# A change to a kernel

A Trainium2 kernel in raw Bass. Each change is traced through the code before it is run; then its result is given, and at the end why.

## The inputs

From the reference program:

~~~python
D_MODEL = 1024
BATCH = 1
SEQ = 256
DEPTH = 2
CONV_CH = 512
N_HEADS = 8
HEAD_DIM = 64
ATTN_CH = N_HEADS * HEAD_DIM
D_MIX = CONV_CH + ATTN_CH
D_IN = 2 * CONV_CH + 3 * ATTN_CH
CONV_K = 31
GRID_W = 64
WIN_R = 8
WIN_C = 16
Q_CB = 16
N_CB = GRID_W // Q_CB
BAND_C = Q_CB + WIN_C
D_FF = 2816
N_EXPERTS = 8
TOP_K = 2
D_FF_EXPERT = 3584
MOE_BLK = 128
N_DENSE = (DEPTH + 1) // 2
N_MOE = DEPTH // 2
D_PLE = 256
LN_EPS = 1e-5
DEEPNORM_ALPHA = (2.0 * DEPTH) ** 0.25
DEEPNORM_BETA = (8.0 * DEPTH) ** -0.25
CTX_LEN = 256
ATT_HEADS = 8
ATT_KV_HEADS = 2
ATT_HEAD_DIM = 64
ATT_WIDTH = ATT_HEADS * ATT_HEAD_DIM
KV_WIDTH = ATT_KV_HEADS * ATT_HEAD_DIM
WINDOW = 128
BLOCK = 128
ROPE_BASE = 10000.0
M_HEADS = 4
M_HEAD_DIM = 128
M_WIDTH = M_HEADS * M_HEAD_DIM
CONV_K_2 = 5
CHUNK = 128
N_DIR = 2
MIX_WIDTH = ATT_WIDTH + M_WIDTH
EPS = 1e-6
IN_COLS = 2 * ATT_WIDTH + 2 * KV_WIDTH + 5 * M_WIDTH + 2 * N_DIR * M_HEADS
_drawn_inputs = setup_inputs
def setup_inputs(seed=0):
    out = dict(first_inputs(seed))
    for name, value in second_inputs(seed + 1).items():
        if name != "x":
            out[name + "_2"] = value
    return out
def setup_inputs(seed=0):
    import zlib
    import numpy as np
    out = dict(_drawn_inputs(seed))
    spreads = {}
    factors = {'b_in': 4.811,
     'conv_b': 4.771,
     'conv_ln_g': 8.0,
     'conv_ln_b': 8.0,
     'rpb': 8.0,
     'ple_gate_b': 8.0,
     'b_ada_2': 5.401,
     'norm_g_2': 8.0,
     'conv_b_2': 176.654,
     'sink_2': 8.0,
     'head_g_2': 8.0,
     'final_g_2': 23.657}
    for name, (base, spread) in spreads.items():
        noise = np.random.default_rng([zlib.crc32(name.encode()), seed]).standard_normal(out[name].shape)
        drawn = base * np.exp(spread * noise) if base else spread * noise
        out[name] = __import__('jax').numpy.asarray(drawn.astype(out[name].dtype))
    for name, factor in factors.items():
        out[name] = (out[name] * factor).astype(out[name].dtype)
    return out
~~~

## The kernel

This version passes the check below. Parts that the changes do not touch are left out, as marked.

~~~python
from contextlib import ExitStack
import numpy as np
import concourse.bass as bass
from concourse import mybir
F32 = mybir.dt.float32
ALU = mybir.AluOpType
ACT = mybir.ActivationFunctionType
AX = mybir.AxisListType
P = 128
T = 256
TT = T // P
D = 1024
KC = D // P
DEPTH = 2
CONV_CH = 512
CC = CONV_CH // P
CONV_K = 31
PAD1 = CONV_K // 2
HEADS = 8
DH = 64
GRID_W = 64
ROWS = T // GRID_W
WIN_C = 16
D_FF = 2816
EXPERTS = 8
TOP_K = 2
D_FFE = 3584
D_PLE = 256
ALPHA = (2.0 * DEPTH) ** 0.25
M_HEADS = 4
M_DH = 128
CONV_K2 = 5
PAD2 = CONV_K2 // 2
SEG2 = T + 2 * PAD2
WINDOW = 128
NEG = -1e30
# ... lines 37 to 43 stand in the diff
UP_PAIRS = GATE_PAIRS + GROUPS_DENSE
UNITS_IN = 10
UNITS_ADA = 3 * D // GW
UNITS_OUT = D // GW
ADA_EARLY = 4
UNITS_IN2 = ["aq", "aq", "ak", "vg", "az", "az", "mk", "mk", "mq", "mq", "mv", "mv", "mz", "mz", "mo", "mo"]
CHUNKS2 = [4, 5, 6, 7, 0, 1, 2, 3]
UNITS_BEFORE_FFN = UNITS_IN + UNITS_ADA + UNITS_OUT + 1 + UNITS_OUT
FIRST_UP = UNITS_BEFORE_FFN - UNITS_OUT
FIRST_DOWN = FIRST_UP + 2 * UP_PAIRS
MOE_START = 2 * UNITS_BEFORE_FFN - UNITS_OUT + 3 * GROUPS_DENSE
MOE_UNITS = 3 * GROUPS_EXPERT
BIG, LITTLE, COL = 96, 32, 32
PAIRS = 3
SEL = PAIRS * (BIG + LITTLE) + LITTLE
STEPS = PAIRS * GROUPS_EXPERT
CTX_STEP = 4
CELLS = GROUPS_EXPERT
MOE_END = MOE_START + EXPERTS * MOE_UNITS + UNITS_OUT
EARLY_GATES = 2
GATE_CELLS = [3, 7]
GATES = -1
UNITS = MOE_END + DEPTH * (len(UNITS_IN2) + UNITS_OUT)
assert STEPS == 3 * CELLS
NORMS = ["in", "conv0", "ln1_0", "ln2_0", "conv1", "ln1_1", "ln2_1", "rms0", "rms1", "final"]
OUTS = [n for n in NORMS if not n.startswith("conv")]
def moe_order():
    for j in range(EARLY_GATES):
        yield GATES, j
    for n in range(STEPS + 1):
        c, i = divmod(n, 3)
        if n < STEPS:
            for k in range(2):
                for r in (1 + n // GROUPS_EXPERT, 5 + n // GROUPS_EXPERT):
                    yield r, 3 * (n % GROUPS_EXPERT) + k
        if i == 0:
            if c:
                yield 4, 3 * (c - 1) + 2
            if c < CELLS:
                yield 0, 3 * c
                yield 0, 3 * c + 1
        elif i == 1:
            yield 4, 3 * c
            yield 4, 3 * c + 1
            yield 0, 3 * c + 2
        if n:
            for r in (1 + (n - 1) // GROUPS_EXPERT, 5 + (n - 1) // GROUPS_EXPERT):
                yield r, 3 * ((n - 1) % GROUPS_EXPERT) + 2
        if i == 0 and c in GATE_CELLS:
            yield GATES, EARLY_GATES + GATE_CELLS.index(c)
def ring_places():
    places, had = [], {}
    for n in range(UNITS):
# ... lines 97 to 103 stand in the diff
        had[slot] = (count + 1, n)
        places.append((slot, count + 1, last))
    return places
class Columns:
    def __init__(self):
        self.at, self.n = {}, 0
    def add(self, name, n):
        self.at[name] = (self.n, n)
        self.n += n
    def __call__(self, name, j=0, n=1):
        a = self.at[name][0] + j
        return slice(a, a + n)
    def all(self, name):
        a, n = self.at[name]
        return slice(a, a + n)
def param_columns():
    c = Columns()
    c.add("ln_in_g", KC), c.add("ln_in_b", KC)
    for l in range(DEPTH):
        for name, n in (("b_a", CC), ("b_g", CC), ("b_q", CC), ("b_k", CC), ("conv_w", CC * CONV_K),
                        ("conv_b", CC), ("conv_ln_g", CC), ("conv_ln_b", CC), ("b_out", KC), ("ln1_g", KC),
                        ("ln1_b", KC), ("ple_gate_b", KC), ("ln2_g", KC), ("ln2_b", KC), ("b_v", CONV_CH),
                        ("b_ada", 3 * KC), ("norm_g", KC), ("conv_w2", 2 * M_HEADS * CONV_K2),
                        ("conv_b2", 2 * M_HEADS), ("gate_b", 4 * M_HEADS), ("sink", HEADS), ("head_g", M_HEADS)):
            c.add(f"{name}{l}", n)
    c.add("w_router", KC * EXPERTS)
    c.add("final_g", KC)
    c.add("cond", KC * 2)
    return c
def const_columns():
    c = Columns()
    for name, n in (("ones", P), ("ident", P), ("zeros", P), ("tri_f", P), ("eps5", 1), ("eps6", 1), ("one", 1), ("fold", COL),
                    ("tri_b", P), ("mask_f", P), ("mask_b", P), ("rot", P), ("cos", T), ("sin", T), ("win_mask", TT * 2 * T), ("slot", BIG), ("capacity", EXPERTS), ("bases", EXPERTS),
                    ("nbr_mask", TT * T), ("before", EXPERTS * EXPERTS)):
        c.add(name, n)
    c.early = c.at["eps5"][0] + 3 + COL
    return c
PC, CN = param_columns(), const_columns()
def build(nc, weights, params, consts, x_t, ctx_t, p_t, rel, out):
    with ExitStack() as ctx:
# ... lines 144 to 149 stand in the diff
        small = sb("small", [P, 400])
        crowded = ctx.enter_context(nc.sbuf_tensor("crowded", [P, EXPERTS + 1], mybir.dt.int32))
        WORK = 31190
        work = sb("work", [P, WORK])
        ps = ctx.enter_context(nc.psum_tensor("ps", [P, 8, 512], F32))
        def carver(space, limit):
            at = [0]
            def carve(*shape):
                n = int(np.prod(shape))
                v = space[:, at[0]:at[0] + n]
                at[0] += n
                assert at[0] <= limit, at[0]
                names = "abcd"[:len(shape)]
                if len(shape) > 1:
                    v = v.rearrange(f"p ({' '.join(names)}) -> p {' '.join(names)}",
                                    **{k: s for k, s in zip(names[1:], shape[1:])})
                return v
            return carve
        cut = carver(small, 400)
        mod = cut(DEPTH, 3 * KC, 2)
        coef = cut(KC, 2)
        bq_s = cut(DEPTH, CC)
        nsink = cut(DEPTH, HEADS)
        rmax, rsum, rinv = cut(4, 2), cut(4, 2), cut(4, 2)
        esink = cut(4, 2)
        logits, gexp = cut(TT, 8), cut(TT, 8)
        gmax, gsum = cut(TT, 8), cut(TT, 1)
        rank_t = cut(TT, 8)
        gi, gf, lf, labs = cut(4, 8), cut(4, 8), cut(4, 8), cut(4, 8)
        cut = carver(work, WORK)
        cen, sq = cut(KC, T), cut(KC, T)
        res, mix1, ple = cut(KC, T), cut(KC, T), cut(KC, T)
        h_tok = cut(TT, D)
        glu, conv_acc = cut(CC, T + 2 * PAD1), cut(CC, T)
        q1, k1, v1 = cut(CC, T), cut(CC, T), cut(TT, CONV_CH)
        relb = cut(TT, HEADS, T)
        prob1, pt1 = cut(3, TT, T), cut(2, TT, T)
        p_sb = cut(DEPTH, 2, T)
        act_sb, silu_sb = cut(2, 2, T), cut(2, 2, T)
        cond_row = cut(2, T)
        std1, rstd1, sig_sb = cut(T), cut(T), cut(2, T)
        cond_s = cut(KC, 32)
# ... lines 192 to 197 stand in the diff
        wsum = work[:, 0:4096]
        xsum = [mix1[:, 2 * i:2 * i + 2, :].rearrange("p a (b c) -> p (a b) c", c=H) for i in range(4)]
        snap = [work[:, PROB + 1024 * i:PROB + 1024 * i + 1024] for i in range(2)]
        quarters = [h_tok[:, i, :].rearrange("p (a b c) -> p a b c", a=4, b=2) for i in range(2)]
        act_q = [work[:, GLU + 512 * i:GLU + 512 * i + 512] for i in range(GROUPS_DENSE - 1)]
        act_q.append(work[:, PROB + 2048:PROB + 2560])
        tsum = [act_sb[:, i].rearrange("p a b -> p (a b)") for i in range(2)]
        cut = carver(relb.rearrange("p a b c -> p (a b c)"), TT * HEADS * T)
        xg, little_y = cut(KC, SEL), cut(512)
        little_s, little_at = cut(2, COL), cut(2, COL)
        y_sb = p_sb.rearrange("p a b c -> p (a b c)")
        cut = carver(h_tok.rearrange("p a b -> p (a b)"), TT * D)
        pair_s, pair_a, pair_at, little_part = cut(2, GW), cut(2, GW), cut(2, GW), cut(512)
        cut = carver(work[:, GLU + 2 * UC:PROB - TT * HEADS * T], 1144)
        sel, gate_row = cut(TT, SEL), cut(T)
        cut = carver(work[:, TAIL:], WORK - TAIL)
        sel_g, gate_diag = cut(TT, (PAIRS + 1) * P), cut(TT, P)
        sel_t = sel_g.rearrange("p a b -> p (a b)").rearrange("p (a b) -> p a b", b=T)
        by_expert, by_rank, spread = cut(6, EXPERTS), cut(6, EXPERTS), cut(6, EXPERTS, EXPERTS)
        place_of, one_hot, over, late_gate = cut(EXPERTS), cut(EXPERTS, EXPERTS), cut(EXPERTS), cut(TT, EXPERTS)
        over_any = cut(1)
        slot_of, gate, counts = by_expert[:, 0:2], by_expert[:, 2:4], by_expert[:, 5]
        cut = carver(work, WORK)
        xn = cut(2, KC, T).rearrange("p e c t -> p c e t")
        cqk = cut(2 * M_HEADS, 2 * T)
        sq2 = cqk
        aq, ak = cut(CC, 2 * T), cut(2 * T)
        aq_at = 8192
        azs, mzs = cut(CC, 2 * T), cut(M_HEADS, 2 * T)
        mix2 = [azs[:, c, :] for c in range(CC)] + [work[:, 2 * T * h:2 * T * h + 2 * T] for h in range(M_HEADS)]
        sq_last = mix1
        pre_at = 4096 * 2 + 2048 + 512 + 2048 * 2
        pre = cut(2 * M_HEADS, 2, SEG2)
        vtok = cut(4, P)
        mv = cut(4, M_HEADS, M_DH + 1)
        mos, hs = cut(4, M_HEADS * M_DH), cut(4, M_HEADS * M_DH)
        state = cut(2 * M_HEADS, M_DH + 1)
        first_wqk, first_wqk_t, first_kw = cut(M_HEADS, P), cut(M_HEADS, P), cut(M_HEADS, P)
        std2, rstd2 = cut(2 * T), cut(2 * T)
        rope_t = std2[:, 0:T]
        prob2_flat = hs.rearrange("p a b -> p (a b)")
        pt2_flat = mos.rearrange("p a b -> p (a b)")
        last_inter_s = cut(M_HEADS, M_DH + 1)
        cs_b, cs_t, cum_a = cut(4, 8), cut(4, 8), cut(4, 8)
        m_run, m_end, m_row, nm_row, c_max, a_max = (cut(8) for _ in range(6))
        ex, wt_pair = cut(4, 8), cut(2, 4, 8)
        den, rms_s, rms_i = cut(M_HEADS), cut(4 * M_HEADS), cut(4 * M_HEADS)
        cut = carver(work[:, pre_at:pre_at + 8 * 2 * SEG2], 8 * 2 * SEG2)
        amask, decay = cut(8, P), cut(8, P)
        num, first_inter_s = cut(M_HEADS, M_DH + 1), cut(M_HEADS, M_DH + 1)
        cut = carver(work[:, aq_at:aq_at + 2560], 2560)
        k_tok, last_wqk_t = cut(4, M_HEADS * P), cut(M_HEADS, P)
        last_wqk, last_kw = (v.rearrange("p (a b) -> p a b", b=P) for v in (std2, rstd2))
        wqk, wqk_t, kw = (first_wqk, last_wqk), (first_wqk_t, last_wqk_t), (first_kw, last_kw)
        inter_s = (first_inter_s, last_inter_s)
        names = """weights_used ones_loaded x_loaded params_loaded late_loaded rel_loaded rel_ready out_stored
            norm_src res_summed sq_summed norm_centered norm_squared norm_std norm_scaled norm_out norm_out_a coef_out
            cond_ready cond_row prep_done glu_gate glu_out qk_out v_out mod_out xo_half x_half conv_mixed
            nbr_scored nbr_max nbr_exp nbr_prob nbr_turned nbr_out
            mix_biased mix_added ple_copied ple_gate ple_out ple_added logits_out gate_exp chosen_out places_out
            crowded_out h_turned ffn_silu ffn_act res_added
            wsum_out down_sums_read tsum_out snap_out quarter_out down_read
            order_out res_ready moe_sel moe_sel_g xg_a xg_d selt_out grow_out
            pair_silu pair_act pair_at_out pair_y_a pair_y_d scattered
            first_silu first_weighted first_act first_added little_copied little_silu little_act little_added
            late_gates late_row late_row_out late_h late_silu late_weighted late_act late_down late_added
            pre_copied vg_out mv_copied aqk_copied azs_out mzs_out mos_out conv2_acc cqk_out rope_out
            lf_abs lf_ln lf_out cum_out row_masked stats_out stats_exp decay_out
            qk_weighted qk_turned keys_turned keys_weighted inter_scaled state_out mh_num mh_out
            mz_copied mo_copied
            mh_sumsq mh_std mh_normed mh_mixed
            att_scored att_max att_exp att_prob att_turned att_out x_added
            ctx_squared ctx_std ctx_scaled ctx_copied
            pad_zeroed dve_order""".split()
        s = {n: ctx.enter_context(nc.semaphore(n)) for n in names}
        weights_in = [ctx.enter_context(nc.semaphore(f"weights_in{i}")) for i in range(MOE_SLOTS)]
        late_in = [ctx.enter_context(nc.semaphore(f"late_in{i}")) for i in range(3)]
        bank_full = [ctx.enter_context(nc.semaphore(f"bank_full{i}")) for i in range(8)]
        block = ctx.enter_context(nc.Block())
        N_LATE = 3
        RING = ring_places()
# ... lines 279 to 333 left out
        for l in range(DEPTH):
# ... lines 335 to 338 left out
        @block.tensor
        def _(eng):
# ... lines 341 to 351 left out
            def next_unit(beside=False):
                slot, count, _ = RING[unit_no[0]]
                unit_no[0] += 1
                eng.wait_ge(weights_in[slot], 16 * count)
# ... lines 356 to 358 left out
                return slot_view(slot)
# ... lines 360 to 365 left out
            def spin(n):
                for _ in range(n):
                    mm(ps[:, 7, :], ones, con[:, 0:512], True, True)
            def norm(name, src, chunks, n, centred=True, bank=0):
                if centred:
                    norm_mean(name, src, chunks, n, bank)
                norm_var(name, chunks, n, centred, bank)
            def norm_mean(name, src, chunks, n, bank=0):
                o = fill(("mean", name), bank, (s["norm_centered"], before(name) + chunks))
                for c in range(chunks):
                    if normk(name) > 1:
                        eng.wait_ge(*source(name, c))
                    last = mm(o[:, 0:n], ones, src[:, c, 0:n], c == 0, c == chunks - 1)
# ... lines 379 to 414 left out
            def features(w, col, o, src, n, kc=KC, wide=GW):
                for c in range(kc):
                    if kc == KC:
                        chunk_ready(c)
                    last = mm(o, w[:, c * wide + col:c * wide + col + P], src[:, c, 0:n], c == 0, c == kc - 1)
                return last
            def tokens(w, cols, o, src, tile):
                for c in range(KC):
                    last = mm(o, src[:, c, tile * P:tile * P + P], w[:, c * GW:c * GW + cols],
# ... lines 424 to 482 left out
            def block1_attention(l, filler):
                eng.wait_ge(s["qk_out"], CC * (l + 1))
                eng.wait_ge(s["v_out"], 2 * (l + 1))
                for i in range(HEADS + 3):
                    next(filler, None)
                    if i < HEADS:
                        b, p0 = 2 + i % 2, DH * (i % 2)
                        o = fill(("s", l, i), b, (s["nbr_scored"], HEADS * l + i + 1))
                        for t in range(TT):
                            last = mm(o[:, t * T:(t + 1) * T], q1[p0:p0 + DH, i // 2, t * P:t * P + P],
                                      k1[p0:p0 + DH, i // 2, :], True, True)
                        last.then_inc(bank_full[b], 1)
                    if 2 <= i < HEADS + 2:
                        h = i - 2
                        b = 4 + h % 2
                        eng.wait_ge(s["nbr_prob"], HEADS * l + h + 1)
                        o = fill(("pt", l, h), b, (s["nbr_turned"], HEADS * l + h + 1))
# ... lines 500 to 504 left out
                    if i >= 3:
                        h = i - 3
                        eng.wait_ge(s["nbr_turned"], HEADS * l + h + 1)
# ... lines 508 to 523 left out
            def ple_products(l):
                eng.wait_ge(s["late_loaded"], 16 * N_LATE)
# ... lines 526 to 535 left out
            def router_beside_embedding():
                products = ple_products(1)
                for _ in range(KC):
# ... lines 539 to 567 left out
            def moe():
# ... lines 569 to 714 left out
                for n in range(STEPS + 1):
# ... lines 716 to 725 left out
                    elif i == 1:
# ... lines 727 to 743 left out
                with eng.If(is_over != 0):
                    for r in readers:
                        eng.wait_ge(*r)
                    with eng.Fori(0, EXPERTS - 1) as it:
# ... lines 748 to 750 left out
                        for g in range(G):
                            for k in range(2):
                                eng.wait_ge(late_in[k], 16 * G * it + 16 * (g + 1))
                                for half in range(2):
                                    for c in range(KC):
                                        at = c * GW + half * P
                                        last = eng.matmul(ps[:, 4 + half, k * T:k * T + T], extra[k][:, at:at + P],
# ... lines 758 to 763 left out
                            for k in range(2):
                                for f in range(KC):
                                    at = k * D + f * P
                                    last = eng.matmul(ps[:, f // 2, (f % 2) * T:(f % 2) * T + T], extra[2][:, at:at + P],
# ... lines 768 to 856 left out
            def first_tile(l, w, c, o, n, e=None):
                for k in range(KC):
# ... lines 859 to 862 left out
                    src = xn_of(k, n) if e is None else xn[:, k, e, :]
                    at = k * GW + (c % 2) * P
                    last = mm(o[:, 0:n] if n == T else halves(o), w[:, at:at + P], src, k == 0, k == KC - 1)
# ... lines 866 to 893 left out
            def block2_first(l, units=None):
# ... lines 895 to 912 left out
                for c in range(CC + 1):
                    b = 4 + c % 4
                    eng.wait_ge(s["aqk_copied"], 5 * l + c + 1)
                    src = aq[:, c, 0:T] if c < CC else ak[:, 0:T]
                    o = fill(("rope", l, c), b, (s["rope_out"], 5 * l + c + 1))
                    mm(o[:, 0:T], con[:, CN.all("rot")], src, True, True).then_inc(bank_full[b], 1)
# ... lines 919 to 984 left out
            def block2_attention(l):
# ... lines 986 to 988 left out
                for n in range(att_rounds(l)):
# ... lines 990 to 999 left out
                    if n < len(items):
                        _, i, qt = items[n]
# ... lines 1002 to 1005 left out
                        for half in range(2):
                            p0 = DH * half
                            o = fill(("as",) + items[n] + (half,), 3 + half, read_by)
                            mm(o[:, cols], aq[p0:p0 + DH, i, qt * P:qt * P + P], ak[p0:p0 + DH, keys], True, True)\
                                .then_inc(bank_full[3 + half], 1)
                    if 3 <= n < len(items) + 3:
                        _, i, qt = items[n - 3]
# ... lines 1013 to 1028 left out
            def attention_beside_projections(l):
# ... lines 1030 to 1032 left out
                for n in range(rounds):
                    now[0] = n
                    next(attention)
                    for _ in range(share(n, rounds, total)):
# ... lines 1037 to 1134 left out
            def mlstm_beside_projections(l):
# ... lines 1136 to 1139 left out
                for _ in range(SCAN_START[l]):
                    next(rest)
                for n in range(SCAN_YIELDS):
                    now[0] = n
                    next(scan)
                    for _ in range(share(n, SCAN_YIELDS, total)):
# ... lines 1146 to 1156 left out
                n = 2 * T if l == 0 else T
                for k in range(CC * half, CC * half + CC):
                    last = mm(o[:, 0:n], w[:, k * GW + (c % 2) * P:k * GW + (c % 2) * P + P], mix2[k][:, 0:n],
                              k % (CC if alone else KC) == 0, (k + 1) % (CC if alone else KC) == 0)
                return last
            def block2_out_start(l):
                eng.wait_ge(s["att_out"], CC * (l + 1))
                started = []
                for c in range(4):
                    if c % 2 == 0:
                        w = next_unit(beside=l == 1)
                        if l == 0 and c == 2:
                            release[0] = False
                    o = fill(("xo", l, c), 4 + c, (s["x_added"], KC * l + c + 1))
                    out_half(l, w, c, o, 0)
                    started.append((w, o))
                return started
            def block2_out(l, started):
                eng.wait_ge(s["mh_mixed"], 4 if l == 0 else 6)
                for c, (w, o) in enumerate(started):
                    if l == 0 and c == 2:
                        release[0] = True
                    out_half(l, w, c, o, 1).then_inc(bank_full[4 + c], 1)
                for c in range(4, KC):
                    if l:
                        w = late_units[c // 2 - 2]
                    elif c % 2 == 0:
                        w = next_unit()
                    o = fill(("xo", l, c), c, (s["x_added"], KC * l + c + 1))
                    if l == 0:
                        out_half(l, w, c, o, 0)
                    out_half(l, w, c, o, 1).then_inc(bank_full[c], 1)
            eng.wait_ge(s["ones_loaded"], 16)
            spin(2)
            eng.wait_ge(s["x_loaded"], 16)
            norm("in", xc, KC, T)
            spin(3)
            for l in range(DEPTH):
                block1_projection(l)
                filler = conditions(l)
                for _ in range(3):
                    next(filler)
                block1_attention(l, filler)
                for _ in filler:
                    pass
                block1_out(l)
                norm_mean_summed(l)
                norm_var(f"ln1_{l}", KC, T, True)
                if l == 0:
                    for _ in ple_products(l):
                        pass
                    ffn()
                    norm_beside_conditions()
                else:
                    router_beside_embedding()
                    turn_tokens()
                    places()
                    moe()
            units = norms_beside_context()
            for l in range(DEPTH):
                if l:
                    norm_var_summed("rms1", KC - 2)
                    context_var()
                block2_first(l, None if l else units)
                attention_beside_projections(l)
                mlstm_beside_projections(l)
                started = block2_out_start(l)
                mlstm_turn(l)
                block2_out(l, started)
            norm_var_summed("final", (KC - 2) * 2)
            assert unit_no[0] == UNITS, (unit_no[0], UNITS)
        def tile(eng, *key):
            b, n = placed[key]
            eng.wait_ge(bank_full[b], n)
            return ps[:, b, :]
        @block.sync
        def _(eng):
# ... lines 1234 to 1239 stand in the diff
                    eng.wait_ge(s["weights_used"], before + 1)
                eng.dma_start(slot_view(slot), weights[unit]).then_inc(weights_in[slot], 16)
            for n in range(MOE_START):
                load(n, n)
                if n == SLOTS - 1:
# ... lines 1245 to 1250 stand in the diff
            eng.wait_ge(s["order_out"], 1)
            base = {}
            for m in range(EARLY_GATES, len(order)):
                rank, unit = order[m]
                if rank == GATES:
                    load(MOE_START + m, MOE_END - UNITS_OUT + unit)
                else:
                    if rank not in base:
                        base[rank] = eng.value_load(crowded[0:1, rank:rank + 1], min_val=0,
                                                    max_val=(EXPERTS - 1) * MOE_UNITS)
                    load(MOE_START + m, base[rank] + (MOE_START + unit))
            for n in range(MOE_END, UNITS):
                load(n, n)
            for c in range(0, KC, 2):
# ... lines 1265 to 1280 stand in the diff
                norm_squares(name, chunks, n, centred, src)
                norm_std(name, chunks, n, centred)
            def norm_squares(name, chunks, n, centred=True, src=None):
                to, a = squares(name, centred), cen if centred else src
                for c in range(chunks):
                    if centred:
                        eng.wait_ge(s["norm_centered"], before(name) + c + 1)
                    else:
                        eng.wait_ge(*source(name, c))
                    eng.activation(to[:, c, 0:n], a[:, c, 0:n], ACT.Square).then_inc(s["norm_squared"], 1)
            def norm_std(name, chunks, n, centred=True):
                o, eps = (std1, "eps5") if centred else (std2, "eps6")
                v = tile(eng, "var", name)
                eng.activation(o[:, 0:n], v[:, 0:n], ACT.Sqrt, bias=con[:, CN(eps)], scale=1.0 / (chunks * P))\
                    .then_inc(s["norm_std"], 1)
            def condition_row(l, u):
                o = tile(eng, "row", l, u)
                eng.activation(cond_row[:, u % 2, :], o[:, 0:GW], ACT.Copy).then_inc(s["cond_row"], 1)
            def conditions(l):
                for u in range(l * ADA_EARLY, UNITS_ADA):
                    condition_row(l, u)
                    yield
            def context_squares():
                eng.wait_ge(s["late_loaded"], 16 * N_LATE)
                for c in range(KC):
                    eng.activation(xn[:, c, 1, :], xc[:, c, T:2 * T], ACT.Square).then_inc(s["ctx_squared"], 1)
            def context_std():
                v = tile(eng, "ctx_var")
                eng.activation(std1, v[:, 0:T], ACT.Sqrt, bias=con[:, CN("eps6")], scale=1.0 / D)\
                    .then_inc(s["ctx_std"], 1)
            def norms_beside_context():
                def copy(c):
                    o = tile(eng, "ctx", c)
                    if c < CC:
                        ins = eng.activation(aq[:, c, T:2 * T], o[:, 0:T], ACT.Copy, scale=DH ** -0.5)
                    else:
                        ins = eng.activation(ak[:, T:2 * T], o[:, 0:T], ACT.Copy)
                    ins.then_inc(s["ctx_copied"], 1)
                norm_squares("ln2_1", KC, T)
                copy(0)
                norm_std("ln2_1", KC, T)
                copy(1)
                norm_squares("rms0", KC, T, centred=False, src=xc)
                copy(2)
                norm_std("rms0", KC, T, centred=False)
                copy(3)
                copy(4)
            def modulate(l):
                eng.wait_ge(s["coef_out"], l + 1)
                for c in range(KC):
                    eng.wait_ge(s["ctx_scaled"], KC * l + c + 1)
                    v = xn[:, c, 1, :]
                    eng.activation(v, v, ACT.Identity, bias=mod[:, l, c, 1:2], scale=coef[:, c, 1:2])\
                        .then_inc(s["norm_out_a"], 1)
            def block1_projection(l):
                for j in range(CC):
                    o = tile(eng, "glu", l, j)
                    if CC * l + j >= 2:
                        eng.wait_ge(s["glu_out"], CC * l + j - 1)
                    eng.activation(sig_sb[:, j % 2, :], o[:, T:2 * T], ACT.Sigmoid, bias=par[:, PC(f"b_g{l}", j)])\
                        .then_inc(s["glu_gate"], 1)
                for j in range(CC):
                    o = tile(eng, "qk", l, j)
                    eng.activation(q1[:, j, :], o[:, 0:T], ACT.Identity, bias=bq_s[:, l, j:j + 1], scale=DH ** -0.5)
                    eng.activation(k1[:, j, :], o[:, T:2 * T], ACT.Identity, bias=par[:, PC(f"b_k{l}", j)])\
                        .then_inc(s["qk_out"], 1)
            def conv_silu(l):
                for j in range(CC):
                    eng.wait_ge(s["norm_scaled"], before(f"conv{l}") + j + 1)
                    eng.activation(mix1[:, j, :], cen[:, j, :], ACT.Silu, bias=par[:, PC(f"conv_ln_b{l}", j)],
                                   scale=par[:, PC(f"conv_ln_g{l}", j)]).then_inc(s["conv_mixed"], 1)
            def block1_attention(l, filler):
                for i in range(HEADS + 4):
                    next(filler, None)
                    if 3 <= i < HEADS + 3:
                        o = tile(eng, "pt", l, i - 3)
                        eng.activation(pt1[:, (i - 3) % 2].rearrange("p a b -> p (a b)"), o, ACT.Copy)\
                            .then_inc(s["nbr_turned"], 1)
                    if i < HEADS:
                        k = HEADS * l + i + 1
# ... lines 1361 to 1379 left out
            def ple_gate(l, c, src, to):
                if KC * l + c >= 2 and not (l and c in (2, 3)):
                    eng.wait_ge(s["ple_out"], KC * l + c - 1)
                eng.activation(to, src, ACT.Sigmoid, bias=par[:, PC(f"ple_gate_b{l}", c)])\
# ... lines 1384 to 1396 left out
            def moe():
# ... lines 1398 to 1410 left out
                for n in range(STEPS + 1):
# ... lines 1412 to 1424 left out
                    elif i == 1:
                        o = tile(eng, "little_h", c)
                        eng.activation(little_part, o, ACT.Copy).then_inc(s["little_copied"], 1)
                    elif i == 2:
# ... lines 1429 to 1436 left out
                    elif n == CTX_STEP + 2:
                        context_std()
                    elif n == CTX_STEP + 4:
# ... lines 1440 to 1443 left out
                with eng.If(is_over != 0):
                    with eng.Fori(0, EXPERTS - 1) as it:
# ... lines 1446 to 1449 left out
                        for g in range(G):
                            eng.wait_ge(s["late_down"], G * it + (g + 1))
                            for k in range(3):
                                eng.dma_start(extra[k], weights[base + (MOE_START + 3 * g + k)]).then_inc(late_in[k], 16)
# ... lines 1454 to 1547 left out
            def block2_attention(l):
                items = att_pairs(l)
                for n in range(att_rounds(l)):
# ... lines 1551 to 1559 left out
                    if n < len(items):
                        _, i, qt = items[n]
# ... lines 1562 to 1564 left out
                        for half in range(2):
# ... lines 1566 to 1568 left out
                            src = pr if qt < TT else tile(eng, "as", *items[n], half)[:, 0:w]
                            eng.activation(esink[:, k % 4, half:half + 1], par[:, PC(f"sink{l}", i + CC * half)],
                                           ACT.Exp, bias=bias)
                            eng.activation(pr, src, ACT.Exp, bias=bias, accum_out=rsum[:, k % 4, half:half + 1])\
# ... lines 1573 to 1662 left out
            for l in range(DEPTH):
# ... lines 1664 to 1666 left out
                for _ in range(3):
# ... lines 1668 to 1670 left out
                for _ in filler:
# ... lines 1672 to 1687 left out
            for l in range(DEPTH):
                if l:
                    norm_squares("rms1", KC, 2 * T, centred=False, src=xc)
# ... lines 1691 to 1699 left out
            norm("final", KC, T, centred=False, src=xc)
        @block.vector
        def _(eng):
# ... lines 1703 to 1710 left out
            def norm(name, src, chunks, n, gain, centred=True, dst=None, beside=None):
                k, base = normk(name), before(name)
                if centred:
                    o = tile(eng, "mean", name)
                    for c in range(chunks):
                        eng.scalar_tensor_tensor(out=cen[:, c, :], in0=o[:, 0:n], scalar=-1.0 / (chunks * P),
                                                 in1=src[:, c, 0:n], op0=ALU.mult, op1=ALU.add)\
                            .then_inc(s["norm_centered"], 1)
                    a, std, rstd = cen, std1, rstd1
                else:
                    a, std, rstd = src, std2, rstd2
# ... lines 1722 to 1757 left out
            def conv(l):
                taps, last = [0] * CC, [0] * CC
                def step(*chunks):
                    for j in chunks:
# ... lines 1762 to 1764 left out
                        src = glu[:, j, tap:tap + T]
                        if tap == 0:
                            eng.wait_ge(s["glu_out"], CC * l + j + 1)
                            ins = eng.tensor_scalar(conv_acc[:, j, :], src, w, par[:, PC(f"conv_b{l}", j)],
                                                    ALU.mult, ALU.add)
                        else:
                            eng.wait_ge(s["dve_order"], last[j])
                            ins = eng.scalar_tensor_tensor(out=conv_acc[:, j, :], in0=src, scalar=w,
# ... lines 1773 to 1795 left out
            def masked_bias(l, t):
                mask = con[:, CN("nbr_mask", t * T, T)].unsqueeze(1).broadcast_to([P, HEADS, T])
                eng.wait_ge(s["rel_loaded"], 16 * ROWS * (l + 1))
                eng.tensor_tensor(relb[:, t], relb[:, t], mask, ALU.add).then_inc(s["rel_ready"], 1)
# ... lines 1800 to 1814 left out
            def block1_attention(l):
                eng.wait_ge(s["rel_ready"], TT * (l + 1))
                for i in range(HEADS + 2):
                    if i >= 2:
                        h = i - 2
                        eng.wait_ge(s["nbr_exp"], 2 * (HEADS * l + h + 1))
# ... lines 1821 to 1825 left out
                    if i < HEADS:
                        k = HEADS * l + i + 1
# ... lines 1828 to 1831 left out
                        eng.tensor_tensor(pr, o.rearrange("p (a b) -> p a b", b=T), relb[:, :, i, :], ALU.add)\
                            .then_inc(s["nbr_scored"], 1)
                        eng.wait_ge(s["nbr_scored"], k)
# ... lines 1835 to 1882 left out
            def by_tokens():
# ... lines 1884 to 1892 left out
                link(eng.tensor_tensor(one_hot, place_of.unsqueeze(1).broadcast_to([P, 8, 8]),
                                       con[:, CN("slot", 0, 8)].unsqueeze(2).broadcast_to([P, 8, 8]), ALU.is_equal))
# ... lines 1895 to 1898 left out
            def choose():
                iota = con[:, CN.all("slot")]
# ... lines 1901 to 1932 left out
            def moe():
# ... lines 1934 to 1963 left out
                for n in range(STEPS + 1):
# ... lines 1965 to 1987 left out
                    elif i == 1:
# ... lines 1989 to 2050 left out
            def ffn():
# ... lines 2052 to 2066 left out
                def unit(number):
                    slot, count, _ = RING[number]
                    eng.wait_ge(weights_in[slot], 16 * count)
                    return slot_view(slot)
# ... lines 2071 to 2223 left out
            def conv2(l):
                for k in range(0, 2 * M_HEADS, 2):
# ... lines 2226 to 2229 left out
                    for tap in range(CONV_K2):
                        for c in (c2, c2 + 1):
                            w = par[:, PC(f"conv_w2{l}", c * CONV_K2 + tap)]
                            src = pre[:, c, 0:sg, tap:tap + T]
                            acc = cqk[:, c, 0:sg * T].rearrange("p (a b) -> p a b", b=T)
                            if tap == 0:
                                conv_before[c] = None
                                ins = eng.tensor_scalar(acc, src, w, None, ALU.mult)
                            else:
                                eng.wait_ge(s["dve_order"], conv_before[c])
                                ins = eng.scalar_tensor_tensor(out=acc, in0=src, scalar=w, in1=acc,
# ... lines 2241 to 2387 left out
            def block2_attention(l):
# ... lines 2389 to 2392 left out
                for n in range(att_rounds(l)):
# ... lines 2394 to 2404 left out
                    if n < len(items):
                        _, i, qt = items[n]
# ... lines 2407 to 2431 left out
            def attention_beside_conv(l):
                attention, conv = block2_attention(l), conv2(l)
                waiting = next(conv)
                for n in range(att_rounds(l)):
                    next(attention)
                    for _ in range(2):
                        if waiting is not None and (waiting[0] == "more" or finished[waiting] + 2 <= n):
                            waiting = next(conv, None)
                for _ in conv:
# ... lines 2441 to 2470 left out
            def prepare():
                eng.wait_ge(s["params_loaded"], 16)
                for l in range(DEPTH):
# ... lines 2474 to 2480 left out
            for l in range(DEPTH):
# ... lines 2482 to 2503 left out
            for l in range(DEPTH):
# ... lines 2505 to 2518 left out
def weight_units(a):
    units = np.zeros((UNITS, P, UC), np.float32)
    n = [0]
    def put(block, slices):
        k, cols = block.shape
        units[n[0]].reshape(P, k // P, UC * P // k)[:, :, 0:cols] = block.reshape(k // P, P, cols).transpose(1, 0, 2)
# ... lines 2525 to 2537 left out
    for l in range(DEPTH):
# ... lines 2539 to 2565 left out
    for l in range(DEPTH):
        w = a["w_in_2"][l]
        seen = {}
        for name in UNITS_IN2:
# ... lines 2570 to 2573 left out
            elif name == "ak":
                columns(w, [(at["ak"], at["ak"] + P)])
            elif name in ("aq", "az"):
# ... lines 2577 to 2587 left out
def param_tile(a):
# ... lines 2589 to 2591 left out
    def row(name, v):
        t[:, PC.all(name)] = v.reshape(1, -1)
    col("ln_in_g", a["ln_in_g"]), col("ln_in_b", a["ln_in_b"])
    for l in range(DEPTH):
        b = a["b_in"][l]
        for i, name in enumerate(("b_a", "b_g", "b_q", "b_k")):
            col(f"{name}{l}", b[i * 512:(i + 1) * 512])
        row(f"b_v{l}", b[2048:])
        t[:, PC.all(f"conv_w{l}")] = a["conv_w"][l].reshape(CONV_K, CC, P).transpose(2, 1, 0).reshape(P, -1)
        t[:, PC.all(f"conv_w2{l}")] = a["conv_w_2"][l].reshape(CONV_K2, 8, P).transpose(2, 1, 0).reshape(P, -1)
        for name in ("conv_b", "conv_ln_g", "conv_ln_b", "b_out", "ln1_g", "ln1_b", "ple_gate_b", "ln2_g", "ln2_b"):
            col(f"{name}{l}", a[name][l])
        col(f"b_ada{l}", a["b_ada_2"][l]), col(f"norm_g{l}", a["norm_g_2"][l])
        col(f"conv_b2{l}", a["conv_b_2"][l]), col(f"head_g{l}", a["head_g_2"][l])
        row(f"gate_b{l}", a["gate_b_2"][l]), row(f"sink{l}", a["sink_2"][l])
    t[:, PC.all("w_router")] = a["w_router"][0].reshape(KC, P, EXPERTS).transpose(1, 0, 2).reshape(P, -1)
    col("final_g", a["final_g_2"])
    t[:, PC.all("cond")] = np.stack([a["c_2"].reshape(-1), a["c_ctx_2"].reshape(-1)]).reshape(2, KC, P)\
        .transpose(2, 1, 0).reshape(P, -1)
    return t
def const_tile():
    t = np.zeros((P, CN.n), np.float32)
    i = np.arange(P)
    t[:, CN.all("ident")] = np.eye(P)
    t[:, CN.all("ones")] = 1
    t[:, CN.all("tri_f")] = i[:, None] <= i[None, :]
    t[:, CN.all("tri_b")] = i[:, None] >= i[None, :]
    t[:, CN.all("mask_f")] = np.where(i[None, :] <= i[:, None], 0, NEG)
    t[:, CN.all("mask_b")] = np.where(i[None, :] >= i[:, None], 0, NEG)
    rot = np.zeros((P, P), np.float32)
    for m in i:
        if m % 32 < 16:
            rot[m + 16, m] = -1
        else:
            rot[m - 16, m] = 1
    t[:, CN.all("rot")] = rot
    inv = np.float32(10000.0) ** (-np.arange(0, DH // 2, 2, dtype=np.float32) / np.float32(DH // 2))
    tok = np.arange(T)
    row, col = (tok // GRID_W).astype(np.float32), (tok % GRID_W).astype(np.float32)
    for m in i:
        ang = (row if m % DH < 32 else col) * inv[m % 16]
        t[m, CN.all("cos")], t[m, CN.all("sin")] = np.cos(ang), np.sin(ang)
    win = np.zeros((P, TT, 2 * T), np.float32)
    nbr = np.zeros((P, TT, T), np.float32)
    kc = np.arange(T) % GRID_W
    for qt in range(TT):
        q = qt * P + i
        win[:, qt, 0:T] = np.where(np.abs(q[:, None] - tok[None, :]) <= WINDOW, 0, NEG)
        w0 = np.clip(q % GRID_W - WIN_C // 2, 0, GRID_W - WIN_C)
        nbr[:, qt] = np.where((kc[None, :] >= w0[:, None]) & (kc[None, :] < w0[:, None] + WIN_C), 0, NEG)
    t[:, CN.all("win_mask")] = win.reshape(P, -1)
    t[:, CN.all("nbr_mask")] = nbr.reshape(P, -1)
    t[:, CN.all("fold")] = i[:, None] % COL == np.arange(COL)[None, :]
    t[:, CN.all("slot")] = np.arange(BIG)[None, :]
    t[:, CN.all("capacity")] = [1e9] + 3 * [BIG] + 4 * [LITTLE]
    t[:, CN.all("bases")] = np.arange(EXPERTS)[None, :] * MOE_UNITS
    e = np.arange(EXPERTS)
    t[:, CN.all("before")] = (e[None, :] < e[:, None]).reshape(1, -1)
    t[:, CN.all("eps5")], t[:, CN.all("eps6")], t[:, CN.all("one")] = 1e-5, 1e-6, 1
    return t
def relative_rows(rpb):
    out = np.zeros((DEPTH, GRID_W, HEADS, 2 * ROWS - 1, GRID_W), np.float32)
    for c in range(GRID_W):
        lo, hi = max(0, c - 15), min(GRID_W, c + 16)
        out[:, c, :, :, lo:hi] = rpb[:, :, 4:4 + 2 * ROWS - 1, lo - c + 15:hi - c + 15]
    return out
def kernel(**inputs):
    import concourse.bacc as _bacc
    from concourse.bass_utils import run_bass_kernel_spmd as _run
    a = {k: np.asarray(v) for k, v in inputs.items()}
    def feature_major(v):
        return np.ascontiguousarray(v.T.reshape(-1, P, v.shape[0]).transpose(1, 0, 2))
    arrays = {
        "weights": weight_units(a),
        "params": param_tile(a),
        "consts": const_tile(),
        "x_t": feature_major(a["x"][0]),
        "ctx_t": feature_major(a["ctx_2"][0]),
# ... lines 2670 to 2676 stand in the diff
    r = _run(nc, [arrays], core_ids=[0])
    y = r.results[0]["out"]
    return np.ascontiguousarray(y.transpose(2, 1, 0).reshape(1, T, D))
~~~

## The check

Each version is built for the chip and then run in the instruction-level simulator with its race detector on. The run must end, and the outputs must be finite and agree with the reference within bounds. A version can fail by a data race, a semaphore race, a deadlock, NaN or inf, wrong values, a read of memory that it has not written, or a refusal by the build. The simulator fills memory that was never written with NaN and refuses most reads of bytes that still belong to an earlier tile.

## Change 1, to the kernel above

~~~diff
--- before.py
+++ after.py
@@ -37,7 +37,8 @@
 UC = 2048
 GW = UC // KC
 SLOTS = 6
-MOE_SLOTS = 11
+MOE_SLOTS = 13
+REL_UNIT = 40
 GROUPS_DENSE = D_FF // GW
 GROUPS_EXPERT = D_FFE // GW
 GATE_PAIRS = D // (2 * GW)
@@ -97,7 +98,7 @@
         if n < MOE_START:
             slot = n % SLOTS
         elif n < MOE_END:
-            slot = (n - MOE_START) % MOE_SLOTS
+            slot = (n - MOE_START + 11) % MOE_SLOTS
         else:
             slot = (n - MOE_END) % SLOTS
         count, last = had.get(slot, (0, -1))
@@ -144,6 +145,7 @@
         def sb(name, shape):
             return ctx.enter_context(nc.sbuf_tensor(name, shape, F32))
         ring = sb("ring", [P, SLOTS, UC])
+        spare = sb("spare", [P, 2 * UC])
         par = sb("par", [P, PC.n])
         con = sb("con", [P, CN.n])
         xc = sb("xc", [P, KC, 2 * T])
@@ -192,6 +194,7 @@
         gcmp, geq = (act_sb[:, i, 0, 0:TT * 64].rearrange("p (a b) -> p a b", b=64) for i in range(2))
         MIX, GLU, PROB, TAIL = 6144, 12288, 21624, 29048
         extra = [work[:, at:at + UC] for at in (0, MIX, GLU, GLU + UC, PROB)]
+        extra += [spare[:, UC * i:UC * i + UC] for i in range(2)]
         def slot_view(slot):
             return ring[:, slot, :] if slot < SLOTS else extra[slot - SLOTS]
         H = T // 2
@@ -1234,6 +1237,11 @@
             eng.dma_start(con[:, 0:CN.early], consts[:, 0:CN.early]).then_inc(s["ones_loaded"], 16)
             eng.dma_start(xc[:, :, 0:T], x_t).then_inc(s["x_loaded"], 16)
             eng.dma_start(par[:, :], params).then_inc(s["params_loaded"], 16)
+            def relative(l):
+                for r in range(ROWS):
+                    p0 = GRID_W * (r % 2)
+                    src = rel[l, :, :, ROWS - 1 - r:2 * ROWS - 1 - r, :].rearrange("c h i j -> c h (i j)")
+                    eng.dma_start(relb[p0:p0 + GRID_W, r // 2, :, :], src).then_inc(s["rel_loaded"], 16)
             def load(n, unit):
                 slot, _, before = RING[n]
                 if before >= 0:
@@ -1245,6 +1253,10 @@
                     eng.dma_start(con[:, CN.early:], consts[:, CN.early:]).then_inc(s["late_loaded"], 16)
                     eng.dma_start(p_sb, p_t).then_inc(s["late_loaded"], 16)
                     eng.dma_start(xc[:, :, T:2 * T], ctx_t).then_inc(s["late_loaded"], 16)
+                    relative(0)
+                elif n == REL_UNIT:
+                    eng.wait_ge(s["nbr_scored"], HEADS)
+                    relative(1)
             order = list(moe_order())
             for m in range(EARLY_GATES):
                 load(MOE_START + m, MOE_END - UNITS_OUT + order[m][1])
@@ -1265,16 +1277,6 @@
                 eng.wait_ge(s["norm_out"], outk("final", c + 1))
                 eng.dma_start(out[:, c:c + 2, :], cen[:, c:c + 2, :]).then_inc(s["out_stored"], 16)
             eng.wait_ge(s["out_stored"], 16 * KC // 2)
-        @block.gpsimd
-        def _(eng):
-            eng.wait_ge(s["late_loaded"], 16 * N_LATE)
-            for l in range(DEPTH):
-                if l:
-                    eng.wait_ge(s["nbr_scored"], HEADS * l)
-                for r in range(ROWS):
-                    p0 = GRID_W * (r % 2)
-                    src = rel[l, :, :, ROWS - 1 - r:2 * ROWS - 1 - r, :].rearrange("c h i j -> c h (i j)")
-                    eng.dma_start(relb[p0:p0 + GRID_W, r // 2, :, :], src).then_inc(s["rel_loaded"], 16)
         @block.scalar
         def _(eng):
             def norm(name, chunks, n, centred=True, src=None):
@@ -2670,7 +2672,7 @@
         "p_t": np.ascontiguousarray(np.stack([feature_major(a["p"][l, 0]) for l in range(DEPTH)], axis=1)),
         "rel": relative_rows(a["rpb"]),
     }
-    nc = _bacc.Bacc("TRN2", target_bir_lowering=False, num_devices=1)
+    nc = _bacc.Bacc("TRN2", target_bir_lowering=False, num_devices=1, dynamic_dma_scratch_size=512)
     args = [nc.dram_tensor(n, v.shape, F32, kind="ExternalInput").ap() for n, v in arrays.items()]
     out = nc.dram_tensor("out", (P, KC, T), F32, kind="ExternalOutput").ap()
     build(nc, *args, out)
~~~

### Trace

1. The diff, hunk by hunk.
- Constants: `MOE_SLOTS` goes 11 to 13; `REL_UNIT = 40` is new.
- `ring_places`: the MoE slot becomes `(n - MOE_START + 11) % MOE_SLOTS`.
- `build`: new SBUF tensor `spare`, `[P, 2 * UC]`.
- `extra` gains two views of `spare`, as slots 11 and 12.
- Sync gains `relative(l)`, which writes `relb` and increments `rel_loaded`.
- Sync calls `relative(0)` after the three `late_loaded` DMAs, and `relative(1)` after unit 40 behind a wait on `nbr_scored`.
- The gpsimd block goes, with its waits on `late_loaded` and `nbr_scored`.
- `Bacc` gets `dynamic_dma_scratch_size=512`.

2. Does SBUF still hold everything? In fp32 words:
- `ring` 6*2048 = 12288; `spare` 4096; `xc` 8*512 = 4096; `small` 400; `crowded` 9; `work` 31190.
- `par`: one layer is 820, so 16 + 1640 + 64 + 8 + 16 = 1744.
- `con`: 512 + 3 + 32 + 512 + 512 + 1024 + 96 + 16 + 512 + 64 = 3283.

The total is 57106 words, or 228424 bytes. The Trainium skill's SBUF page gives 224 KiB (229376 bytes) active per partition, less the descriptor scratch, normally 16 KiB. With 512 bytes of scratch, about 228,700 remain, so about 280 are spare. Rounding each tensor up to 32 bytes would add 20 for `con`, 28 for `crowded` and 8 for `work`, 56 in all. It fits. The scratch is the Pool queue's descriptor carveout, and the only printed Pool DMAs are the ones removed.

3. Slots by hand. `GW` = 256, `GROUPS_DENSE` = 11, `UNITS_ADA` = 12, `UNITS_OUT` = 4. `UNITS_BEFORE_FFN` = 10+12+4+1+4 = 31, so `MOE_START` = 62-4+33 = 91. `GROUPS_EXPERT` = 14, `MOE_UNITS` = 42, so `MOE_END` = 91+336+4 = 431.
- m=0 takes slot 11 and m=1 slot 12, count 1, last -1: no `weights_used` wait, and `spare` has no earlier user. `next_unit` waits for 16 on `weights_in[11]` and `weights_in[12]`, which `range(MOE_SLOTS)` creates.
- m=2 takes slot 0, last used by unit 90 (90 % 6 = 0), so the load waits for `weights_used` 91. m=7 takes slot 5, last unit 89.
- m=8 takes slot 6, which is `extra[0]`.

Can the m=8 load hit live `work` bytes? Slots 6 to 10 have no earlier unit, but every load with m >= 2 follows `eng.wait_ge(s["order_out"], 1)`. Previously these slots were first loaded at m=6 to 10, behind the same wait; now at m=8 to 12. That gate is unchanged and the loads are later in order.

4. The far end. m=339 gives slot (339+11) % 13 = 12. The last unit in slot 6 is m=333. After `MOE_END`, slot `n % 6`-style reuse still takes its last user from `had`, so `load(n, n)` waits for the true last reader. The late-expert loop overwrites `extra[0]` to `extra[2]` behind a wait on `late_down`, and all 340 ordered units are the same as before. Nothing here depends on 11.

5. Can the new wait at unit 40 deadlock Sync? It needs `nbr_scored` 8, from layer 0 attention. PE reaches that with the 10 input units and part of the 12 condition units, all numbered below 22. Units 0 to 40 are already issued at the wait, and the ring recycles on units used before them. The relative DMAs need only `rel` and `relb`. Layer 1's attention units come after unit 40's phase. No cycle appears.

6. Do the `relb` writes collide? `relb` is words 17528 to 21624 of `work`. `act_q` covers `GLU` 12288 to 17408, plus `PROB`+2048 and up, so the dense FFN does not touch it. Layer 1's write follows `nbr_scored` 8, which is signalled by the Vector add that reads `relb[:, :, i, :]`, the last head included. Closed by `eng.wait_ge(s["nbr_scored"], HEADS)`.

7. Is `rel_loaded` countable? Four DMAs give 64 for layer 0, and `masked_bias` waits for `16 * ROWS * (l + 1)` = 64. Layer 1's four start only after `nbr_scored` 8, which follows `rel_ready`, which follows that wait. No increment from layer 1 can fill layer 0's count.

8. The waits that left with the gpsimd block: `nbr_scored` was moved; `eng.wait_ge(s["late_loaded"], 16 * N_LATE)` was not. What rested on it? `masked_bias` on Vector reads `con[:, CN("nbr_mask", t * T, T)]`. `CN.early` is 512+3+32 = 547, while `nbr_mask` starts at word 2707, so it arrives in `consts[:, CN.early:]`, signalled on `late_loaded`. The printed function waits only on `rel_loaded`. Before, 64 on `rel_loaded` implied 48 on `late_loaded`, since the rel DMAs were issued after it. Now they are merely issued behind it on the same queue.

9. Does queue order replace it? The Trainium skill's DMA page says completion is not FIFO per issuing engine, and that the completion semaphore is the ordering an author has. Against that, a semaphore increment is strongly ordered after earlier writes of its SDMA engine; 128 and 64 partitions would both use 16 engines, so silicon may well have the mask landed. That is a property of shapes, not a wait on the semaphore, and a detector that follows semaphores gets no edge from the `con` DMA to the Vector read. The printed Vector waits (`params_loaded`, `rel_loaded` and others) hold none on `late_loaded`; some of its lines are left out and could hold one.

10. Other readers of late data: `ple_products` and `context_squares` wait on `late_loaded` themselves, and the rest come after the wait in `ple_products`. Only the mask read lost its order.

11. Weighing: space, slots, deadlock and counts close. The remaining fault is the unordered pair, the late `con` DMA write and Vector's layer 0 `nbr_mask` read. The forecast is a data race there, with doubt over whether the detector accepts same-queue order and over the unprinted Vector lines.

Verdict before the run: it fails with a data race (chance of passing: 39 in 100).

### Result

The version passed the check. It also gave the right result on a Trainium2 chip.

## Why change 1 passed

A near version deadlocked:

~~~text
DeadlockException: Deadlock detected!
simulate(): machine quiescent with 29 timeline(s) still parked — deadlock:
  core 0 I-13947: parked on SemWait { wait: SyncWait { sync_type: semaphore, id: 100, ant_name: Some("weights_used"), wait_mode: sem_ge_imm, wait_value: Some(430), wait_reg: None }, receive_overhead_ns: 0 }
  core 0 I-15290: parked on SemWait { wait: SyncWait { sync_type: semaphore, id: 250, ant_name: Some("bank_full2"), wait_mode: sem_ge_imm, wait_value: Some(57), wait_reg: None }, receive_overhead_ns: 8 }
[cut]
~~~

From that version to this one:

~~~diff
--- before.py
+++ after.py
@@ -99,5 +99,5 @@
             slot = n % SLOTS
         elif n < MOE_END:
-            slot = (n - MOE_START) % MOE_SLOTS
+            slot = (n - MOE_START + 11) % MOE_SLOTS
         else:
             slot = (n - MOE_END) % SLOTS
~~~

The fragile place is the handover from the MoE ring to the block 2 units. `load` waits for `weights_used` at `before + 1`, where `before` is the last unit in the same slot. Unit 431, the first after `MOE_END`, takes slot 0.

With `(n - MOE_START) % MOE_SLOTS` and 13 slots, m=338 has remainder 0, so slot 0 last held unit 429 and unit 431 waits for 430. That is the message's `weights_used` value, so I-13947 is the Sync load of unit 431. Unit 429 is the second-last MoE unit in `moe_order`. The other printed party waits on `bank_full2` for 57. Likely PE was itself waiting for unit 431 before it counted unit 429 as used; that part is cut from the message.

With `(n - MOE_START + 11) % MOE_SLOTS`, m=327 to 332 are the last in slots 0 to 5 and m=338 and 339 fall in slots 11 and 12. Units 431 to 436 then wait for 419 to 424. The original 11-slot ring, which passed, waited for 422 to 427, so this version asks for less at each of these six loads, and still waits for the slot's true last user. These counts come from the code; the deadlock comes from the message.

The trace in hindsight. Step 9 made the forecast. It cited the strongly ordered semaphore write, then assumed "a detector that follows semaphores gets no edge". The printed shapes give 128 and 64 partitions, so k = 16 on each of these DMAs by the Trainium skill's DMA page. Each engine's increment lands after that engine's earlier writes, across queues, so the 64 that `masked_bias` awaits on `rel_loaded` implies that the mask has landed. The page's warning about completion order concerns a later DMA on fewer engines. The simulator accepted the version, but does not show whether it was this order that it credited.

Step 4 missed the real risk. It stopped at "true last reader" and said "Nothing here depends on 11". Working out slot 0's last unit with and without the offset gives 418 against 429. It never asked whether that reader finishes before unit 431 is needed. Step 5 looked for a cycle only at unit 40. The space, slot and column counts of the other steps recount correctly.

To carry over. When a ring's size changes, work out which unit last held each slot that the next phase loads first, and compare those waits with the passing ring's. When a wait on a DMA semaphore is dropped, work out k for both DMAs before calling the order lost.
